# Rescheduling of head rotation, softmax steps and convolution taps, PE warm-up transposes, and finer-grained output stores

A Trainium2 kernel in raw Bass, reviewed for correctness before it was run.

## The reference

~~~python
import jax, jax.numpy as jnp
from jax import lax
import numpy as np
D_MODEL = 2048
BATCH = 1
SEQ = 256
DEPTH = 1
N_HEADS = 16
N_KV_HEADS = 4
HEAD_DIM = D_MODEL // N_HEADS
GROUP = N_HEADS // N_KV_HEADS
Q_BLOCK = 128
ROPE_THETA = 10000.0
AXIS_DIM = HEAD_DIM // 2
GRID_W = 64
CONV_WIDTH = D_MODEL // 2
CONV_KERNEL = 31
D_FF = 4 * D_MODEL
PLE_DIM = 256
N_BRANCHES = 2
EPS = 1e-6
Q_W = N_HEADS * HEAD_DIM
KV_W = N_KV_HEADS * HEAD_DIM
IN_W = 2 * CONV_WIDTH + Q_W + 2 * KV_W + N_BRANCHES * D_MODEL
kernel_name = "hybrid_conformer_gqa_axial_gated_encoder_block"
def rms_norm(x, g):
    xf = x.astype(jnp.float32)
    y = xf * lax.rsqrt(jnp.mean(xf * xf, axis=-1, keepdims=True) + EPS)
    return (y * g.astype(jnp.float32)).astype(x.dtype)
def layer_norm(x, g, b):
    xf = x.astype(jnp.float32)
    mu = jnp.mean(xf, axis=-1, keepdims=True)
    xc = xf - mu
    y = xc * lax.rsqrt(jnp.mean(xc * xc, axis=-1, keepdims=True) + EPS)
    return (y * g.astype(jnp.float32) + b.astype(jnp.float32)).astype(x.dtype)
def rope_half(x, ang):
    n = ang.shape[-1]
    cos = jnp.cos(ang)[None, :, None, :].astype(x.dtype)
    sin = jnp.sin(ang)[None, :, None, :].astype(x.dtype)
    x1, x2 = x[..., :n], x[..., n:]
    return jnp.concatenate([x1 * cos - x2 * sin, x2 * cos + x1 * sin], axis=-1)
def axial_rope(x, ang_row, ang_col):
    return jnp.concatenate([rope_half(x[..., :AXIS_DIM], ang_row),
                            rope_half(x[..., AXIS_DIM:], ang_col)], axis=-1)
def conformer_branch(u_a, u_b, w_dw, ln_g, ln_b, w_proj):
    u = u_a * jax.nn.sigmoid(u_b)
    u = lax.conv_general_dilated(
        u, w_dw[:, None, :].astype(u.dtype), window_strides=(1,),
        padding=[(CONV_KERNEL // 2, CONV_KERNEL // 2)],
        dimension_numbers=("NWC", "WIO", "NWC"),
        feature_group_count=CONV_WIDTH)
    u = jax.nn.silu(layer_norm(u, ln_g, ln_b))
    return u @ w_proj
def attention_branch(q, k, v, q_g, k_g, w_proj):
    B, S, _ = q.shape
    rows = S // GRID_W
    row = jnp.repeat(jnp.arange(rows, dtype=jnp.int32), GRID_W)
    col = jnp.tile(jnp.arange(GRID_W, dtype=jnp.int32), rows)
    inv_freq = ROPE_THETA ** (-jnp.arange(0, AXIS_DIM, 2, dtype=jnp.float32) / AXIS_DIM)
    ang_row = row.astype(jnp.float32)[:, None] * inv_freq[None, :]
    ang_col = col.astype(jnp.float32)[:, None] * inv_freq[None, :]
    q = q.reshape(B, S, N_HEADS, HEAD_DIM)
    k = k.reshape(B, S, N_KV_HEADS, HEAD_DIM)
    v = v.reshape(B, S, N_KV_HEADS, HEAD_DIM)
    q = axial_rope(rms_norm(q, q_g), ang_row, ang_col)
    k = axial_rope(rms_norm(k, k_g), ang_row, ang_col)
    n_blk = S // Q_BLOCK
    qb = q.reshape(B, n_blk, Q_BLOCK, N_KV_HEADS, GROUP, HEAD_DIM)
    qb = qb.transpose(1, 0, 3, 4, 2, 5)
    kt = k.transpose(0, 2, 1, 3)
    vt = v.transpose(0, 2, 1, 3)
    scale = HEAD_DIM ** -0.5
    def one_block(qblk):
        s = jnp.einsum("bkgqd,bksd->bkgqs", qblk, kt).astype(jnp.float32) * scale
        pr = jax.nn.softmax(s, axis=-1).astype(vt.dtype)
        return jnp.einsum("bkgqs,bksd->bkgqd", pr, vt)
    o = lax.map(one_block, qb)
    o = o.transpose(1, 0, 4, 2, 3, 5).reshape(B, S, Q_W)
    return o @ w_proj
def setup_inputs(seed: int = 0) -> dict:
    key = jax.random.key(seed)
    ks = jax.random.split(key, 24)
    f32 = jnp.float32
    def nrm(k, shape, scale):
        return jax.random.normal(k, shape, f32) * scale
    def gain(k, shape):
        return 1.0 + 0.02 * jax.random.normal(k, shape, f32)
    return {
        "x": nrm(ks[0], (BATCH, SEQ, D_MODEL), 1.0),
        "p": nrm(ks[1], (DEPTH, BATCH, SEQ, PLE_DIM), 1.0),
        "norm_mix": gain(ks[2], (DEPTH, D_MODEL)),
        "w_in": nrm(ks[3], (DEPTH, D_MODEL, IN_W), D_MODEL ** -0.5),
        "w_dw": nrm(ks[4], (DEPTH, CONV_KERNEL, CONV_WIDTH), CONV_KERNEL ** -0.5),
        "conv_ln_g": gain(ks[5], (DEPTH, CONV_WIDTH)),
        "conv_ln_b": nrm(ks[6], (DEPTH, CONV_WIDTH), 0.02),
        "w_conv_proj": nrm(ks[7], (DEPTH, CONV_WIDTH, D_MODEL), CONV_WIDTH ** -0.5),
        "q_norm": gain(ks[8], (DEPTH, HEAD_DIM)),
        "k_norm": gain(ks[9], (DEPTH, HEAD_DIM)),
        "w_attn_proj": nrm(ks[10], (DEPTH, Q_W, D_MODEL), Q_W ** -0.5),
        "w_out": nrm(ks[11], (DEPTH, D_MODEL, D_MODEL), D_MODEL ** -0.5),
        "norm_ffn": gain(ks[12], (DEPTH, D_MODEL)),
        "w_ff1": nrm(ks[13], (DEPTH, D_MODEL, D_FF), D_MODEL ** -0.5),
        "w_ff2": nrm(ks[14], (DEPTH, D_FF, D_MODEL), D_FF ** -0.5),
        "norm_ple": gain(ks[15], (DEPTH, D_MODEL)),
        "w_ple_gate": nrm(ks[16], (DEPTH, D_MODEL, D_MODEL), D_MODEL ** -0.5),
        "w_ple_proj": nrm(ks[17], (DEPTH, PLE_DIM, D_MODEL), PLE_DIM ** -0.5),
        "norm_final": gain(ks[18], (D_MODEL,)),
    }
def reference(x, p, norm_mix, w_in, w_dw, conv_ln_g, conv_ln_b, w_conv_proj,
              q_norm, k_norm, w_attn_proj, w_out, norm_ffn, w_ff1, w_ff2,
              norm_ple, w_ple_gate, w_ple_proj, norm_final):
    split_at = list(np.cumsum([CONV_WIDTH, CONV_WIDTH, Q_W, KV_W, KV_W, D_MODEL]))
    for i in range(DEPTH):
        h = rms_norm(x, norm_mix[i])
        z = h @ w_in[i]
        c_a, c_b, q, k, v, g_c, g_a = jnp.split(z, split_at, axis=-1)
        y_c = conformer_branch(c_a, c_b, w_dw[i], conv_ln_g[i], conv_ln_b[i], w_conv_proj[i])
        y_a = attention_branch(q, k, v, q_norm[i], k_norm[i], w_attn_proj[i])
        merged = jax.nn.sigmoid(g_c) * y_c + jax.nn.sigmoid(g_a) * y_a
        x = x + merged @ w_out[i]
        h = rms_norm(x, norm_ffn[i])
        x = x + jnp.square(jax.nn.relu(h @ w_ff1[i])) @ w_ff2[i]
        gate = jax.nn.sigmoid(rms_norm(x, norm_ple[i]) @ w_ple_gate[i])
        x = x + gate * (p[i] @ w_ple_proj[i])
    return rms_norm(x, norm_final)
_drawn_inputs = setup_inputs
def setup_inputs(seed=0):
    import zlib
    import numpy as np
    out = dict(_drawn_inputs(seed))
    spreads = {}
    factors = {'norm_mix': 7.076,
     'conv_ln_g': 28.752,
     'conv_ln_b': 29.118,
     'q_norm': 8.0,
     'k_norm': 8.0,
     'norm_ffn': 9.369,
     'norm_ple': 200.0,
     'norm_final': 22.427,
     'p': 8.0,
     'w_ple_gate': 8.0,
     'w_ple_proj': 8.0}
    for name, (base, spread) in spreads.items():
        noise = np.random.default_rng([zlib.crc32(name.encode()), seed]).standard_normal(out[name].shape)
        drawn = base * np.exp(spread * noise) if base else spread * noise
        out[name] = __import__('jax').numpy.asarray(drawn.astype(out[name].dtype))
    for name, factor in factors.items():
        out[name] = (out[name] * factor).astype(out[name].dtype)
    return out
~~~

## The kernel before

This version passed the check below.

Parts that the change does not touch are left out, as marked.

~~~python
import concourse.bass as bass
from concourse import mybir
from contextlib import ExitStack
P = 128
T = 256
TT = T // P
D = 2048
KT = D // P
COLS = 512
NB = D // COLS
HD = 128
KVH = 4
GROUP = COLS // HD
CW = D // 2
CT_TILES = CW // P
TAPS = 31
FF_QUARTERS = 4
PLE = 256
EPS = 1e-6
RING = 4
CHUNK_KT = 2
CHUNK = CHUNK_KT * COLS
LAG = RING - 1
IN_A, IN_B, IN_Q, IN_K, IN_V, IN_GC, IN_GA = 0, 2, 4, 8, 9, 10, 14
JOBS = [("b", 0, 0), ("a", 0, 0), ("b", 1, 0), ("a", 1, 0), ("k", 0, 0), ("v", 0, 0)]
# ... lines 26 to 39 left out
START = [0]
for job in JOBS:
    START.append(START[-1] + chunks_of(job[0]))
FIRST = {}
for number, job in enumerate(JOBS):
    FIRST.setdefault(job[0], number)
LOOP_JOBS = 2 * NB
LOOP_FIRST = FIRST["ff1"] + 1
LOOP_COUNT = FF_QUARTERS - 1
LOOP_END = LOOP_FIRST + LOOP_JOBS * LOOP_COUNT
LOOP_CHUNKS = START[LOOP_FIRST + LOOP_JOBS] - START[LOOP_FIRST]
UNITS = KVH * TT
UNIT_JOB = FIRST["q"] + 3
def turned(j):
    kind, _, quarter = JOBS[j]
    return kind in ("a", "k", "q", "conv_proj", "out", "ff1") or (kind == "ff2" and quarter == FF_QUARTERS - 1)
def squared_sums(j):
    kind, _, quarter = JOBS[j]
    return kind in ("out", "ple_gate") or (kind == "ff2" and quarter == FF_QUARTERS - 1)
STEPS = [[] for _ in range(START[-1] + 2 * LAG)]
for j, (kind, _, _) in enumerate(JOBS):
    end = START[j + 1] - 1
    if kind in ("k", "q"):
        for at, step in ((0, "squares0"), (1, "squares1"), (2, "drain"), (3, "rotate0"), (4, "rotate1"), (6, "turn")):
            STEPS[end + at].append((step, j))
        continue
    STEPS[end].append(("drain", j))
    if squared_sums(j):
        STEPS[end + 1].append(("row_squares", j))
    if turned(j):
        STEPS[end + 3].append(("turn", j))
STEPS[START[0] + 4].append(("rms", 0))
STEPS[START[FIRST["ff1"]] + 3].append(("rms", 1))
STEPS[START[FIRST["ple_proj"]] + 3].append(("rms", 2))
for u in range(UNITS):
    for at, step in ((4, "scores"), (5, "scale"), (7, "probs"), (9, "values")):
        STEPS[START[UNIT_JOB + u] + at].append((step, u))
NORM_START = START[FIRST["attn_proj"]] + 5
for at, step in ((0, "conv_sum"), (3, "mean"), (5, "square_sum"), (8, "variance"), (11, "silu"), (13, "channels")):
    STEPS[NORM_START + at].append((step, 0))
STEPS[START[FIRST["out"] + 1] + 5].append(("turn_p", 0))
TURN, SPLIT = {}, {}
for steps in STEPS:
    for step in steps:
        if step[0] in ("turn", "probs", "values", "turn_p"):
            TURN[step] = len(TURN)
            if step[0] in ("values", "turn_p") or (step[0] == "turn" and JOBS[step[1]][0] not in ("a", "k", "q")):
                SPLIT[step] = len(SPLIT)
X_PARTS = {0: 1, 2: 2, 4: 3}
X_TURNS = {0: 2, 2: 3}
VECS_AT = 4
VEC = {"norm_mix": (0, KT), "norm_ffn": (KT, KT), "norm_ple": (2 * KT, KT),
       "ln_g": (3 * KT, CT_TILES), "ln_b": (3 * KT + CT_TILES, CT_TILES)}
VECS = 3 * KT + 2 * CT_TILES
TAP_ORDER = [TAPS // 2] + [k for k in range(TAPS) if k != TAPS // 2]
TAP_RUN = 4
TAP_COUNT = TAPS * CT_TILES
TAPS_PER_CHUNK = 2
TAP_START = START[2] + 6
X_SQUARES = [TT * NB + which * TT * NB + (TT * GROUP * (1 + KVH) if which else 0) for which in range(4)]
def after(value, per_round, i):
    return value if i is None else value + i * per_round
def program(nc, x, p, norm_mix, w_in, w_dw, conv_ln_g, conv_ln_b, w_conv_proj, q_norm, k_norm,
            w_attn_proj, w_out, norm_ffn, w_ff1, w_ff2, norm_ple, w_ple_gate, w_ple_proj,
            norm_final, rope_cos, rope_sin, out):
    f32, f32r, bf16 = mybir.dt.float32, mybir.dt.float32r, mybir.dt.bfloat16
    ALU, ACT, AX = mybir.AluOpType, mybir.ActivationFunctionType, mybir.AxisListType
    weights = {"attn_proj": w_attn_proj, "conv_proj": w_conv_proj, "out": w_out,
               "ple_proj": w_ple_proj, "ple_gate": w_ple_gate}
    in_job = {"a": IN_A, "b": IN_B, "q": IN_Q, "k": IN_K, "v": IN_V, "gate_conv": IN_GC, "gate_attn": IN_GA}
    top = [nc.sbuf_base + 31 & ~31]
    def place(name, shape, dt=f32, at=None):
        size = 2 if dt == bf16 else 4
        for s in shape[1:]:
            size *= s
# ... lines 115 to 177 left out
    with ctx:
        def sem(name):
            return ctx.enter_context(nc.semaphore(name))
        sums = ctx.enter_context(nc.psum_tensor("sums", [P, 2, TT, COLS], f32))
        turn_ps = ctx.enter_context(nc.psum_tensor("turn_ps", [P, NB * T], f32))
        score_ps = ctx.enter_context(nc.psum_tensor("score_ps", [P, GROUP * T], f32))
# ... lines 184 to 195 left out
        x_high = sem("x_high")
        x_low = sem("x_low")
        tables_ready = sem("tables_ready")
        high_ready = sem("high_ready")
        low_ready = sem("low_ready")
        chunk_used = sem("chunk_used")
        drained = [sem("drained0"), sem("drained1")]
        sig_ready = sem("sig_ready")
        relu_ready = sem("relu_ready")
        q_ready = sem("q_ready")
        turn_done = sem("turn_done")
        turn_high = sem("turn_high")
        turn_moved = sem("turn_moved")
        squares_done = sem("squares_done")
        mean_ready = sem("mean_ready")
        head_mean = sem("head_mean")
        head_ready = sem("head_ready")
        factor_ready = sem("factor_ready")
        var_ready = sem("var_ready")
# ... lines 215 to 242 left out
        def _(sp):
            x_v = x[0].rearrange("(t p) n -> p t n", p=P)
            def load_x(n):
                cols = slice(n * COLS, (n + 1) * COLS)
                sp.dma_start(x_nat[:, :, cols], x_v[:, :, cols]).then_inc(x_loaded[n], 16)
            def load_tables():
                for name, src in (("norm_ffn", norm_ffn), ("norm_ple", norm_ple), ("ln_g", conv_ln_g),
                                  ("ln_b", conv_ln_b)):
                    at, count = VEC[name]
                    sp.dma_start(vec_nat[at:at + count, :], src[0].rearrange("(r n) -> r n", n=P))\
                      .then_inc(vecs_loaded, 16)
                sp.dma_start(taps_nat[:, :], w_dw[0]).then_inc(vecs_loaded, 16)
                sp.dma_start(cos_nat[:, :, :], rope_cos.rearrange("(t p) n -> p t n", p=P)).then_inc(rope_loaded, 16)
                sp.dma_start(sin_nat[:, :, :], rope_sin.rearrange("(t p) n -> p t n", p=P)).then_inc(rope_loaded, 16)
                sp.dma_start(gain_nat[:, 0, :], q_norm.broadcast_to([P, HD])).then_inc(rope_loaded, 16)
                sp.dma_start(gain_nat[:, 1, :], k_norm.broadcast_to([P, HD])).then_inc(rope_loaded, 16)
            def load(j, n, i=None):
                kind, b, quarter = JOBS[j]
                c = START[j] + n
                if c >= RING:
                    sp.wait_ge(low_ready, after(c - RING + 1, LOOP_CHUNKS, i))
                row, col = n * CHUNK_KT * P, b * COLS
                if kind in in_job:
                    src = w_in[0, row:row + CHUNK_KT * P, (in_job[kind] + b) * COLS:(in_job[kind] + b + 1) * COLS]
                elif kind == "ff1":
                    col = after(quarter * D + col, D, i)
                    src = w_ff1[0, row:row + CHUNK_KT * P, bass.ds(col, COLS)]
                elif kind == "ff2":
                    row = after(quarter * D + row, D, i)
                    src = w_ff2[0, bass.ds(row, CHUNK_KT * P), col:col + COLS]
                else:
                    src = weights[kind][0, row:row + CHUNK_KT * P, col:col + COLS]
                sp.dma_start(raw[:, c % RING, :].rearrange("p (t n) -> p t n", t=CHUNK_KT),
                             src.rearrange("(t p) n -> p t n", p=P)).then_inc(raw_loaded[c % RING], 16)
            load_x(0)
            for j in range(LOOP_FIRST):
                for n in range(chunks_of(JOBS[j][0])):
                    load(j, n)
                    if START[j] + n < NB - 1:
                        load_x(n + 1)
                    if START[j] + n == RING:
                        load_tables()
                if j == FIRST["attn_proj"]:
                    sp.wait_ge(turn_moved, TURN["values", UNITS - 1] + 1)
                    sp.dma_start(x_nat[:, :, :], x_v).then_inc(again_loaded, 16)
                if j == FIRST["conv_proj"]:
                    sp.wait_ge(conv_normed, 1)
                    sp.dma_start(p_nat[:, :, :], p[0, 0].rearrange("(t p) n -> p t n", p=P)).then_inc(p_loaded, 16)
                if j == FIRST["ff1"]:
                    wait_drained(sp, FIRST["out"] - 1)
                    sp.dma_start(final_gain[:, :], norm_final.rearrange("(a n) -> a n", a=1).broadcast_to([P, D]))\
                      .then_inc(gain_loaded, 16)
            with sp.Fori(0, LOOP_COUNT) as i:
                for j in range(LOOP_FIRST, LOOP_FIRST + LOOP_JOBS):
                    for n in range(chunks_of(JOBS[j][0])):
                        load(j, n, i)
            for j in range(LOOP_END, len(JOBS)):
                for n in range(chunks_of(JOBS[j][0])):
                    load(j, n)
            out_v = out[0].rearrange("(t p) n -> p t n", p=P)
            for t in range(TT):
                for half, ready in ((0, out_high), (1, out_low)):
                    cols = slice(half * CW, (half + 1) * CW)
                    sp.wait_ge(ready, t + 1)
                    sp.dma_start(out_v[:, t, cols], x_nat[:, t, cols]).then_inc(out_stored, 16)
            sp.wait_ge(out_stored, 16 * 2 * TT)
        @block.gpsimd
        def _(pool):
            pool.memset(ident[:, :], 0.0).then_inc(ident_made, 1)
            pool.memset(mean_w[:, :], 1.0 / CW).then_inc(ident_made, 1)
            pool.wait_ge(ident_made, 2)
            pool.affine_select(out=ident[:, :], in_=ident[:, :], compare_op=ALU.not_equal, fill=1.0,
                               base=0, pattern=[[-1, P]], channel_multiplier=1).then_inc(ident_made, 1)
            pool.memset(minus_half[:, :], -0.5).then_inc(ident_made, 1)
            pool.wait_ge(ident_made, 4)
            def rms(which, toks=slice(0, TT)):
                means[0] += 1
                pool.wait_ge(mean_ready, means[0])
# ... lines 321 to 324 left out
            for n in range(1 + KVH):
                pool.wait_ge(squares_done, X_SQUARES[0] + TT * GROUP * (n + 1))
                pool.tensor_scalar(head_ms[:, :], head_sq[:, :], 1.0 / HD, EPS, ALU.mult, ALU.add).then_inc(head_mean, 1)
                pool.wait_ge(head_mean, n + 1)
                pool.tensor_tensor(head_rstd[:, :], head_ms[:, :], minus_half[:, :], ALU.pow).then_inc(head_ready, 1)
# ... lines 330 to 340 left out
        def _(pe):
            def transposes(dst, src):
# ... lines 343 to 346 left out
                return last
            def begin_turn(step, i=None):
                if TURN[step]:
                    pe.wait_ge(turn_moved, after(TURN[step], NB, i))
            def turn(j, i=None):
                kind, n, _ = JOBS[j]
                cols = slice(n * COLS, (n + 1) * COLS)
                begin_turn(("turn", j), i)
                if kind in ("k", "q"):
                    pe.wait_ge(q_ready, j - FIRST["k"] + 1 - (kind == "q"))
                else:
                    wait_drained(pe, j, i)
                src = {"a": glu[:, :, :], "k": q_nat[:, :, :], "q": q_nat[:, :, :], "conv_proj": gate_c[:, :, cols],
                       "out": x_nat[:, :, cols], "ff1": squared[:, :, :], "ff2": x_nat[:, :, cols]}[kind]
                transposes(turn_ps, src).then_inc(turn_done, 1)
            def scores(u):
                g, t = divmod(u, TT)
                pe.wait_ge(turn_moved, TURN["turn", FIRST["q"] + g] + 1)
                if u:
                    pe.wait_ge(exp_ready, u)
# ... lines 367 to 370 left out
            def turn_probs(u):
# ... lines 372 to 377 left out
                last.then_inc(turn_done, 1)
            def values(u):
                begin_turn(("values", u))
                wait_drained(pe, FIRST["v"])
                for s in range(TT):
                    last = pe.matmul(turn_ps[:, 0:COLS], v_nat[:, s, u // TT * HD:(u // TT + 1) * HD],
# ... lines 384 to 415 left out
            def products(j, i=None):
# ... lines 417 to 462 left out
                for t in range(TT if by_chunk < count else 0):
                    for n in range(by_chunk, count):
                        if t == 0:
                            pe.wait_ge(low_ready, START[j] + n + 1)
                        last = three_passes(n, [t])
                    last.then_inc(tile_done, 1)
            def turn_x(n):
                pe.wait_ge(x_loaded[n], 16)
                if n >= 2:
                    pe.wait_ge(x_low, n - 1)
                transposes((turn_ps, score_ps)[n % 2], x_nat[:, :, n * COLS:(n + 1) * COLS]).then_inc(x_turned, 1)
            def turn_vectors():
                pe.wait_ge(vecs_loaded, 16 * len(VEC))
                pe.transpose(sums[:, 1, 0, P:P + VECS], vec_nat[:, :], ident[0:VECS, 0:VECS])
                for ct in range(CT_TILES):
                    last = pe.transpose(sums[:, 1, 1, ct * 32:ct * 32 + TAPS], taps_nat[:, ct * P:(ct + 1) * P],
                                        ident[0:TAPS, 0:TAPS])
                last.then_inc(vecs_turned, 1)
            pe.wait_ge(ident_made, 3)
            turn_x(0)
            pe.wait_ge(mix_loaded, 16)
            pe.transpose(sums[:, 1, 0, 0:KT], vec_nat[0:KT, :], ident[0:KT, 0:KT]).then_inc(vecs_turned, 1)
            turn_x(1)
            for j in range(LOOP_FIRST):
                products(j)
            with pe.Fori(0, LOOP_COUNT) as i:
                for j in range(LOOP_FIRST, LOOP_FIRST + LOOP_JOBS):
                    products(j, i)
            for j in range(LOOP_END, len(JOBS)):
                products(j)
        def gain_of(kt, name):
            return vecs[:, VEC[name][0] + kt:VEC[name][0] + kt + 1]
        def stationary_of(step):
            what, m = step
            if what == "values":
                toks = slice(m % TT * P, (m % TT + 1) * P)
                heads = slice(m // TT * GROUP, (m // TT + 1) * GROUP)
# ... lines 500 to 511 left out
        def _(act):
            squares = [0]
            def square(src, total, scale=1.0):
                if squares[0] >= 2:
                    act.wait_ge(squares_done, squares[0] - 1)
# ... lines 517 to 519 left out
            def sum_squares(which, n):
                for t in range(TT):
                    square(x_nat[:, t, n * COLS:(n + 1) * COLS], sum_sq[:, which, t, n:n + 1])
            def drain(j, i=None):
                kind, n, quarter = JOBS[j]
                cols = slice(n * COLS, (n + 1) * COLS)
                src = sums[:, j % 2]
                which = {"ff1": 1, "ple_gate": 2}.get(kind, 0)
                if kind in ("b", "k", "v", "q", "gate_conv", "gate_attn", "ff1", "ple_proj", "ple_gate"):
                    wait_used(act, START[j + 1] - 1, i)
                    if kind != "ple_proj" and n == 0:
                        act.wait_ge(rstd_ready, which + 1)
# ... lines 532 to 537 left out
                if kind in ("k", "q"):
                    if kind == "q":
                        act.wait_ge(turn_done, TURN["turn", j - 1 if n else FIRST["k"]] + 1)
                    act.wait_ge(factor_ready, j - FIRST["k"] + 1 - (kind == "q"))
                    for t in range(TT):
                        for h in range(GROUP):
# ... lines 544 to 562 left out
                if kind == "ple_proj":
                    act.activation(ple_out[:, n, :, :], src, ACT.Copy).then_inc(drained[j % 2], 1)
                if kind == "ple_gate":
                    if n:
# ... lines 567 to 570 left out
            def head_squares(j, t):
                wait_used(act, START[j + 1] - 1)
                if JOBS[j][0] == "k":
                    act.wait_ge(rstd_ready, 1)
                for h in range(GROUP):
                    at = t * GROUP + h
                    square(sums[:, j % 2, t, h * HD:(h + 1) * HD], head_sq[:, at:at + 1], rstd[:, 0, t:t + 1])
            def move(step, i=None):
                act.wait_ge(turn_done, after(TURN[step] + 1, NB, i))
                if step not in SPLIT:
                    what, m = step
                    if what == "probs":
                        dst = probs_t[:, :, :].rearrange("p s n -> p (s n)")
                    else:
# ... lines 585 to 587 left out
                        dst = dst.rearrange("p k t -> p (k t)")
                    act.activation(dst, turn_ps[:, :], ACT.Copy).then_inc(turn_moved, 1)
                    return
                hi, _, gain = stationary_of(step)
# ... lines 592 to 599 left out
            def exponentials(u):
                act.wait_ge(bias_ready, u + 1)
                if u:
                    act.wait_ge(turn_done, TURN["probs", u - 1] + 1)
                for h in range(GROUP):
                    last = act.activation(probs[:, h, :], score_ps[:, h * T:(h + 1) * T], ACT.Exp,
# ... lines 606 to 613 left out
            def after_chunk(c, i=None):
                for what, m in STEPS[c - LAG] if c >= LAG else []:
                    if what == "drain":
                        drain(m, i)
                    if what in ("turn", "probs", "values", "turn_p"):
                        move((what, m), i)
                    if what == "squares0":
                        head_squares(m, 0)
                    if what == "squares1":
                        head_squares(m, 1)
                    if what == "row_squares":
                        wait_drained(act, m)
                        sum_squares({"out": 1, "ff2": 2, "ple_gate": 3}[JOBS[m][0]], JOBS[m][1])
                    if what == "scores":
                        exponentials(m)
                    if what == "scale":
                        scale_probs(m)
                    if what == "mean":
                        act.wait_ge(centred, 1)
                        act.activation(glu_t[:, :, :], conv[:, :, :], ACT.Square).then_inc(conv_sq, 1)
                    if what == "variance":
                        act.wait_ge(var_ready, 1)
                        act.activation(ln_factor[:, :], ln_factor[:, :], ACT.Sqrt).then_inc(root_ready, 1)
# ... lines 637 to 642 left out
                    if what == "channels":
                        act.wait_ge(silu_ready, 1)
                        act.activation(c_hi[:, :, :], conv[:, :, :], ACT.Copy).then_inc(chan_high, 1)
            def split_high(j, n, i=None):
                c = START[j] + n
                act.wait_ge(raw_loaded[c % RING], after(16 * (c // RING + 1), 16 * LOOP_CHUNKS // RING, i))
                if c >= RING:
                    wait_used(act, c - RING, i)
                act.activation(w_hi[:, c % RING, :], raw[:, c % RING, :], ACT.Copy).then_inc(high_ready, 1)
                if c in X_PARTS:
                    x_high_parts(X_PARTS[c])
                if c == VECS_AT + LAG:
                    act.wait_ge(vecs_turned, 2)
                    act.activation(vecs[:, KT:VECS], sums[:, 1, 0, P + KT:P + VECS], ACT.Copy).then_inc(vecs_ready, 1)
                    act.activation(taps[:, :, 0:TAPS], sums[:, 1, 1, 0:CT_TILES * 32]
                                   .rearrange("p (c k) -> p c k", k=32)[:, :, 0:TAPS], ACT.Copy).then_inc(vecs_ready, 1)
                if NB <= c < 2 * NB:
                    sum_squares(0, c - NB)
                after_chunk(c, i)
            def x_high_parts(n):
                act.wait_ge(x_turned, n + 1)
                src = (turn_ps, score_ps)[n % 2]
                for kt in range(NB):
                    last = act.activation(a_hi[:, n * NB + kt, :], src[:, kt * T:(kt + 1) * T], ACT.Copy,
                                          scale=gain_of(n * NB + kt, "norm_mix"))
                last.then_inc(x_high, 1)
            act.dma_start(vec_nat[0:KT, :], norm_mix[0].rearrange("(r n) -> r n", n=P)).then_inc(mix_loaded, 16)
            act.wait_ge(vecs_turned, 1)
            act.activation(vecs[:, 0:KT], sums[:, 1, 0, 0:KT], ACT.Copy).then_inc(vecs_ready, 1)
            act.wait_ge(vecs_ready, 1)
            x_high_parts(0)
            for j in range(LOOP_FIRST):
                for n in range(chunks_of(JOBS[j][0])):
                    split_high(j, n)
            with act.Fori(0, LOOP_COUNT) as i:
                for j in range(LOOP_FIRST, LOOP_FIRST + LOOP_JOBS):
# ... lines 679 to 683 left out
            last_job, last_block = len(JOBS) - 1, NB - 1
            wait_drained(act, last_job - 1)
            for t in range(TT):
                act.wait_ge(tile_done, t + 1)
                act.activation(ple_sig[:, t, :], sums[:, last_job % 2, t, :], ACT.Sigmoid, scale=rstd[:, 2, t:t + 1])\
                   .then_inc(sig_ready, 1)
                wait_drained(act, last_job + 2 * t)
                square(x_nat[:, t, last_block * COLS:], sum_sq[:, 3, t, last_block:NB])
                act.wait_ge(rstd_ready, 4 + t)
                act.activation(x_nat[:, t, 0:CW], x_nat[:, t, 0:CW], ACT.Copy, scale=rstd[:, 3, t:t + 1])\
                   .then_inc(out_high, 1)
        @block.vector
        def _(dve):
            steps = [0]
            def settle(ins):
                steps[0] += 1
                ins.then_inc(vector_step, 1)
                dve.wait_ge(vector_step, steps[0])
            def mean_squares(which, toks=slice(0, TT)):
                settle(dve.tensor_reduce(mean_sq[:, which, toks], sum_sq[:, which, toks, :], AX.X, ALU.add))
                dve.tensor_scalar(mean_sq[:, which, toks], mean_sq[:, which, toks], 1.0 / D, EPS, ALU.mult, ALU.add)\
                   .then_inc(mean_ready, 1)
            def rotate_partners(j):
# ... lines 707 to 709 left out
                for t in range(TT):
# ... lines 711 to 713 left out
                    for s in range(2):
                        last = dve.tensor_tensor(dst[:, :, :, s, :], src[:, :, :, 1 - s, :],
                                                 table[:, :, s, :].unsqueeze(1).to_broadcast([P, GROUP, 2, HD // 4]),
                                                 ALU.mult)
                settle(last)
            def rotate_own(j):
                which = int(JOBS[j][0] == "k")
                for t in range(TT):
                    src = q_nat[:, t, :].rearrange("p (h d) -> p h d", h=GROUP)
                    last = dve.tensor_tensor(src, src, rope_c[which][:, t, :].unsqueeze(1).to_broadcast([P, GROUP, HD]),
                                             ALU.mult)
                settle(last)
                dve.tensor_tensor(q_nat[:, :, :], q_nat[:, :, :], rotated[:, :, :], ALU.add).then_inc(q_ready, 1)
            def drain(j, i=None):
                kind, n, quarter = JOBS[j]
                cols = slice(n * COLS, (n + 1) * COLS)
                src = sums[:, j % 2]
                done = drained[j % 2]
                if kind in ("a", "attn_proj", "conv_proj", "out", "ff2"):
                    wait_used(dve, START[j + 1] - 1, i)
                if kind == "a":
                    wait_drained(dve, j - 1)
                    dve.wait_ge(rstd_ready, 1)
                    if n:
                        dve.wait_ge(turn_done, TURN["turn", j - 2] + 1)
                    for t in range(TT):
                        last = dve.scalar_tensor_tensor(out=glu[:, t, :], in0=src[:, t, :], scalar=rstd[:, 0, t:t + 1],
                                                        in1=glu_sig[:, t, :], op0=ALU.mult, op1=ALU.mult)
                    last.then_inc(done, 1)
                if kind == "attn_proj":
                    if n == 0:
                        wait_drained(dve, FIRST["attn_proj"] - 1)
                        wait_drained(dve, FIRST["attn_proj"] - 2)
                    dve.tensor_tensor(gate_a[:, :, cols], src, gate_a[:, :, cols], ALU.mult).then_inc(done, 1)
                if kind == "conv_proj":
                    settle(dve.tensor_tensor(gate_c[:, :, cols], src, gate_c[:, :, cols], ALU.mult))
                    dve.tensor_tensor(gate_c[:, :, cols], gate_c[:, :, cols], gate_a[:, :, cols], ALU.add)\
                       .then_inc(done, 1)
                if kind == "out":
                    if n == 0:
                        dve.wait_ge(again_loaded, 16)
                    dve.tensor_tensor(x_nat[:, :, cols], src, x_nat[:, :, cols], ALU.add).then_inc(done, 1)
                if kind == "ff2":
                    dve.tensor_tensor(x_nat[:, :, cols], src, x_nat[:, :, cols], ALU.add).then_inc(done, 1)
                if kind == "ff1":
                    dve.wait_ge(relu_ready, after(quarter * NB + n + 1, NB, i))
                    dve.wait_ge(turn_done, after(TURN["turn", j], NB, i))
                    for t in range(TT):
                        last = dve.scalar_tensor_tensor(out=squared[:, t, :], in0=src[:, t, :],
                                                        scalar=rstd[:, 1, t:t + 1], in1=relu[:, t, :],
                                                        op0=ALU.mult, op1=ALU.mult)
                    last.then_inc(done, 1)
                if kind == "ple_gate":
                    dve.wait_ge(sig_ready, n + 1)
                    wait_drained(dve, FIRST["ple_proj"] + n)
                    settle(dve.tensor_tensor(ple_sig[:, :, :], ple_sig[:, :, :], ple_out[:, n, :, :], ALU.mult))
                    dve.tensor_tensor(x_nat[:, :, cols], x_nat[:, :, cols], ple_sig[:, :, :], ALU.add).then_inc(done, 1)
            def move(step, i=None):
                hi, lo, gain = stationary_of(step)
                src = turn_view(hi)
                dve.wait_ge(turn_high, after(SPLIT[step] + 1, NB, i))
                if gain:
                    for kt in range(NB):
# ... lines 777 to 788 left out
            def reciprocals(u):
                dve.wait_ge(exp_ready, u + 1)
                dve.reciprocal(exp_rec[:, :], exp_sum[:, :]).then_inc(rec_ready, 1)
            def tap(m):
                run, at = divmod(m, TAPS * TAP_RUN)
                k, ct = TAP_ORDER[at // TAP_RUN], run * TAP_RUN + at % TAP_RUN
                if at == 0:
                    dve.wait_ge(turn_moved, TURN["turn", 1 + 2 * run] + 1)
                shift = k - TAPS // 2
                lo, hi = max(0, -shift), min(T, T - shift)
                factor = taps[:, ct, k:k + 1]
                if at < TAP_RUN:
                    dve.tensor_scalar(conv[:, ct, :], glu_t[:, ct, :], factor, None, ALU.mult).then_inc(tap_done, 1)
                    return
                dve.wait_ge(tap_done, m - TAP_RUN + 1)
                dve.scalar_tensor_tensor(out=conv[:, ct, lo:hi], in0=glu_t[:, ct, lo + shift:hi + shift], scalar=factor,
                                         in1=conv[:, ct, lo:hi], op0=ALU.mult, op1=ALU.add).then_inc(tap_done, 1)
            def after_chunk(c, i=None):
                for what, m in STEPS[c - LAG] if c >= LAG else []:
                    if what == "drain":
                        drain(m, i)
                    if (what, m) in SPLIT:
                        move((what, m), i)
                    if what == "rms":
                        dve.wait_ge(squares_done, X_SQUARES[m])
                        mean_squares(m)
                    if what == "rotate0":
                        rotate_partners(m)
                    if what == "rotate1":
                        rotate_own(m)
                    if what == "scores":
                        biases(m)
                    if what == "scale":
                        reciprocals(m)
                    if what == "conv_sum":
                        dve.wait_ge(tap_done, TAP_COUNT)
                        dve.tensor_reduce(chan_sum[:, :], conv[:, :, :].rearrange("p c t -> p t c"), AX.X, ALU.add)\
                           .then_inc(conv_summed, 1)
                    if what == "mean":
                        dve.wait_ge(stat_done, 1)
                        mean = score_ps[:, 0:T].unsqueeze(1).to_broadcast([P, CT_TILES, T])
                        dve.tensor_tensor(conv[:, :, :], conv[:, :, :], mean, ALU.subtract).then_inc(centred, 1)
# ... lines 831 to 834 left out
                    if what == "variance":
# ... lines 836 to 840 left out
                        factor = ln_factor[:, :].unsqueeze(1).to_broadcast([P, CT_TILES, T])
                        dve.tensor_tensor(conv[:, :, :], conv[:, :, :], factor, ALU.mult).then_inc(conv_normed, 1)
                    if what == "channels":
                        dve.wait_ge(chan_high, 1)
                        dve.tensor_tensor(c_lo[:, :, :], conv[:, :, :], c_hi[:, :, :].bitcast(f32), ALU.subtract)\
                           .then_inc(chan_ready, 1)
            def split_low(j, n, i=None):
                c = START[j] + n
                dve.wait_ge(high_ready, after(c + 1, LOOP_CHUNKS, i))
                dve.tensor_tensor(w_lo[:, c % RING, :], raw[:, c % RING, :], w_hi[:, c % RING, :].bitcast(f32),
                                  ALU.subtract).then_inc(low_ready, 1)
                if c in X_PARTS:
                    x_low_parts(X_PARTS[c])
                if c == START[1]:
                    rope_tables()
                after_chunk(c, i)
                if c >= TAP_START:
                    for m in range((c - TAP_START) * TAPS_PER_CHUNK,
                                   min((c - TAP_START + 1) * TAPS_PER_CHUNK, TAP_COUNT)):
                        tap(m)
            def rope_tables():
                dve.wait_ge(rope_loaded, 64)
                for which in range(2):
                    dve.tensor_tensor(rope_c[which][:, :, :], cos_nat[:, :, :],
                                      gain_nat[:, which, :].unsqueeze(1).to_broadcast([P, TT, HD]), ALU.mult)
                    gain = gain_nat[:, which, :].rearrange("p (a s f) -> p a s f", a=2, s=2)
                    for t in range(TT):
                        sine = sin_nat[:, t, :].rearrange("p (a s f) -> p a s f", a=2, s=2)
                        dst = rope_s[which][:, t, :].rearrange("p (a s f) -> p a s f", a=2, s=2)
                        for s in range(2):
                            last = dve.tensor_tensor(dst[:, :, s, :], sine[:, :, s, :], gain[:, :, 1 - s, :], ALU.mult)
                last.then_inc(tables_ready, 1)
                dve.wait_ge(tables_ready, 1)
# ... lines 874 to 900 left out
            last_job, last_block = len(JOBS) - 1, NB - 1
            last_cols = slice(last_block * COLS, D)
            for t in range(TT):
                dve.wait_ge(sig_ready, NB + t)
                settle(dve.tensor_tensor(ple_sig[:, t, :], ple_sig[:, t, :], ple_out[:, last_block, t, :], ALU.mult))
                dve.tensor_tensor(x_nat[:, t, last_cols], x_nat[:, t, last_cols], ple_sig[:, t, :], ALU.add)\
                   .then_inc(drained[last_job % 2], 1)
                dve.wait_ge(squares_done, X_SQUARES[3] - TT + t + 1)
                mean_squares(3, slice(t, t + 1))
                dve.wait_ge(rstd_ready, 4 + t)
                dve.tensor_scalar(x_nat[:, t, CW:CW + COLS], x_nat[:, t, CW:CW + COLS], rstd[:, 3, t:t + 1], None,
                                  ALU.mult)
                dve.scalar_tensor_tensor(out=x_nat[:, t, last_cols], in0=x_nat[:, t, last_cols],
                                         scalar=rstd[:, 3, t:t + 1], in1=final_gain[:, last_cols],
                                         op0=ALU.mult, op1=ALU.mult).then_inc(out_low, 1)
INPUTS = ["x", "p", "norm_mix", "w_in", "w_dw", "conv_ln_g", "conv_ln_b", "w_conv_proj", "q_norm", "k_norm",
          "w_attn_proj", "w_out", "norm_ffn", "w_ff1", "w_ff2", "norm_ple", "w_ple_gate", "w_ple_proj", "norm_final"]
def rope_constants():
    import numpy as np
    grid, theta, axis = 64, 10000.0, HD // 2
    freq = np.float32(theta) ** (-np.arange(0, axis, 2, dtype=np.float32) / np.float32(axis))
# ... lines 922 to 927 left out
def kernel(**inputs):
# ... lines 929 to 935 left out
    for name, a in [(n, inputs[n]) for n in INPUTS] + [("rope_cos", cos), ("rope_sin", sin)]:
        a = np.ascontiguousarray(a)
        arrays[f"in_{name}"] = a
        args.append(nc.dram_tensor(f"in_{name}", a.shape, mybir.dt.from_np(a.dtype), kind="ExternalInput").ap())
    args.append(nc.dram_tensor("out_0", (1, T, D), mybir.dt.from_np(np.dtype("float32")), kind="ExternalOutput").ap())
# ... lines 941 to 944 left out
~~~

## The change

The change smooths the per-chunk load on the engines of a hand-scheduled encoder block. The final rotation add becomes its own step two chunks later, and the softmax is spread over separate exp, sums and scale steps. A table, `TAPS_AT`, gives a chunk one convolution tap where the Vector engine is busy, and two or three where it is not. At the start, dummy transposes keep the PE array active while inputs arrive and the `norm_mix` load moves to the SP queue; at the end, the output leaves in 512-column pieces as soon as each is scaled.

~~~diff
--- before.py
+++ after.py
@@ -59,9 +59,10 @@
 STEPS = [[] for _ in range(START[-1] + 2 * LAG)]
 for j, (kind, _, _) in enumerate(JOBS):
     end = START[j + 1] - 1
     if kind in ("k", "q"):
-        for at, step in ((0, "squares0"), (1, "squares1"), (2, "drain"), (3, "rotate0"), (4, "rotate1"), (6, "turn")):
+        for at, step in ((0, "squares0"), (1, "squares1"), (2, "drain"), (3, "rotate0"), (4, "rotate1"), (6, "rotate2"),
+                         (8, "turn")):
             STEPS[end + at].append((step, j))
         continue
     STEPS[end].append(("drain", j))
     if squared_sums(j):
@@ -71,9 +72,9 @@
 STEPS[START[0] + 4].append(("rms", 0))
 STEPS[START[FIRST["ff1"]] + 3].append(("rms", 1))
 STEPS[START[FIRST["ple_proj"]] + 3].append(("rms", 2))
 for u in range(UNITS):
-    for at, step in ((4, "scores"), (5, "scale"), (7, "probs"), (9, "values")):
+    for at, step in ((4, "scores"), (5, "exp"), (6, "sums"), (7, "scale"), (9, "probs"), (11, "values")):
         STEPS[START[UNIT_JOB + u] + at].append((step, u))
 NORM_START = START[FIRST["attn_proj"]] + 5
 for at, step in ((0, "conv_sum"), (3, "mean"), (5, "square_sum"), (8, "variance"), (11, "silu"), (13, "channels")):
     STEPS[NORM_START + at].append((step, 0))
@@ -93,10 +94,14 @@
 VECS = 3 * KT + 2 * CT_TILES
 TAP_ORDER = [TAPS // 2] + [k for k in range(TAPS) if k != TAPS // 2]
 TAP_RUN = 4
 TAP_COUNT = TAPS * CT_TILES
-TAPS_PER_CHUNK = 2
 TAP_START = START[2] + 6
+TAPS_AT = [range(0)] * START[-1]
+for c in range(TAP_START, START[-1]):
+    done = TAPS_AT[c - 1].stop
+    busy = any(step[0] in ("rotate0", "rotate1", "rotate2", "scores", "values") for step in STEPS[c - LAG])
+    TAPS_AT[c] = range(done, min(done + (1 if busy else 3 if c % 3 == 0 else 2), TAP_COUNT))
 X_SQUARES = [TT * NB + which * TT * NB + (TT * GROUP * (1 + KVH) if which else 0) for which in range(4)]
 def after(value, per_round, i):
     return value if i is None else value + i * per_round
 def program(nc, x, p, norm_mix, w_in, w_dw, conv_ln_g, conv_ln_b, w_conv_proj, q_norm, k_norm,
@@ -201,8 +206,9 @@
         chunk_used = sem("chunk_used")
         drained = [sem("drained0"), sem("drained1")]
         sig_ready = sem("sig_ready")
         relu_ready = sem("relu_ready")
+        own_ready = sem("own_ready")
         q_ready = sem("q_ready")
         turn_done = sem("turn_done")
         turn_high = sem("turn_high")
         turn_moved = sem("turn_moved")
@@ -273,8 +279,9 @@
                 else:
                     src = weights[kind][0, row:row + CHUNK_KT * P, col:col + COLS]
                 sp.dma_start(raw[:, c % RING, :].rearrange("p (t n) -> p t n", t=CHUNK_KT),
                              src.rearrange("(t p) n -> p t n", p=P)).then_inc(raw_loaded[c % RING], 16)
+            sp.dma_start(vec_nat[0:KT, :], norm_mix[0].rearrange("(r n) -> r n", n=P)).then_inc(mix_loaded, 16)
             load_x(0)
             for j in range(LOOP_FIRST):
                 for n in range(chunks_of(JOBS[j][0])):
                     load(j, n)
@@ -300,13 +307,13 @@
                 for n in range(chunks_of(JOBS[j][0])):
                     load(j, n)
             out_v = out[0].rearrange("(t p) n -> p t n", p=P)
             for t in range(TT):
-                for half, ready in ((0, out_high), (1, out_low)):
-                    cols = slice(half * CW, (half + 1) * CW)
-                    sp.wait_ge(ready, t + 1)
+                for n, ready, count in ((0, out_high, 1), (2, out_low, 1), (1, out_high, 2), (3, out_low, 2)):
+                    cols = slice(n * COLS, (n + 1) * COLS)
+                    sp.wait_ge(ready, t * 2 + count)
                     sp.dma_start(out_v[:, t, cols], x_nat[:, t, cols]).then_inc(out_stored, 16)
-            sp.wait_ge(out_stored, 16 * 2 * TT)
+            sp.wait_ge(out_stored, 16 * NB * TT)
         @block.gpsimd
         def _(pool):
             pool.memset(ident[:, :], 0.0).then_inc(ident_made, 1)
             pool.memset(mean_w[:, :], 1.0 / CW).then_inc(ident_made, 1)
@@ -477,12 +484,17 @@
                 for ct in range(CT_TILES):
                     last = pe.transpose(sums[:, 1, 1, ct * 32:ct * 32 + TAPS], taps_nat[:, ct * P:(ct + 1) * P],
                                         ident[0:TAPS, 0:TAPS])
                 last.then_inc(vecs_turned, 1)
+            def warm_up(count):
+                for n in range(count):
+                    pe.transpose(sums[:, 0, n // NB % TT, n % NB * P:(n % NB + 1) * P], ident[:, :], ident[:, :])
             pe.wait_ge(ident_made, 3)
-            turn_x(0)
+            warm_up(12)
             pe.wait_ge(mix_loaded, 16)
             pe.transpose(sums[:, 1, 0, 0:KT], vec_nat[0:KT, :], ident[0:KT, 0:KT]).then_inc(vecs_turned, 1)
+            turn_x(0)
+            warm_up(12)
             turn_x(1)
             for j in range(LOOP_FIRST):
                 products(j)
             with pe.Fori(0, LOOP_COUNT) as i:
@@ -623,9 +635,9 @@
                         head_squares(m, 1)
                     if what == "row_squares":
                         wait_drained(act, m)
                         sum_squares({"out": 1, "ff2": 2, "ple_gate": 3}[JOBS[m][0]], JOBS[m][1])
-                    if what == "scores":
+                    if what == "exp":
                         exponentials(m)
                     if what == "scale":
                         scale_probs(m)
                     if what == "mean":
@@ -665,9 +677,8 @@
                 for kt in range(NB):
                     last = act.activation(a_hi[:, n * NB + kt, :], src[:, kt * T:(kt + 1) * T], ACT.Copy,
                                           scale=gain_of(n * NB + kt, "norm_mix"))
                 last.then_inc(x_high, 1)
-            act.dma_start(vec_nat[0:KT, :], norm_mix[0].rearrange("(r n) -> r n", n=P)).then_inc(mix_loaded, 16)
             act.wait_ge(vecs_turned, 1)
             act.activation(vecs[:, 0:KT], sums[:, 1, 0, 0:KT], ACT.Copy).then_inc(vecs_ready, 1)
             act.wait_ge(vecs_ready, 1)
             x_high_parts(0)
@@ -689,10 +700,12 @@
                    .then_inc(sig_ready, 1)
                 wait_drained(act, last_job + 2 * t)
                 square(x_nat[:, t, last_block * COLS:], sum_sq[:, 3, t, last_block:NB])
                 act.wait_ge(rstd_ready, 4 + t)
-                act.activation(x_nat[:, t, 0:CW], x_nat[:, t, 0:CW], ACT.Copy, scale=rstd[:, 3, t:t + 1])\
-                   .then_inc(out_high, 1)
+                for n in range(2):
+                    cols = slice(n * COLS, (n + 1) * COLS)
+                    act.activation(x_nat[:, t, cols], x_nat[:, t, cols], ACT.Copy, scale=rstd[:, 3, t:t + 1])\
+                       .then_inc(out_high, 1)
         @block.vector
         def _(dve):
             steps = [0]
             def settle(ins):
@@ -721,9 +734,11 @@
                 for t in range(TT):
                     src = q_nat[:, t, :].rearrange("p (h d) -> p h d", h=GROUP)
                     last = dve.tensor_tensor(src, src, rope_c[which][:, t, :].unsqueeze(1).to_broadcast([P, GROUP, HD]),
                                              ALU.mult)
-                settle(last)
+                last.then_inc(own_ready, 1)
+            def rotate_sum(j):
+                dve.wait_ge(own_ready, j - FIRST["k"] + 1 - (JOBS[j][0] == "q"))
                 dve.tensor_tensor(q_nat[:, :, :], q_nat[:, :, :], rotated[:, :, :], ALU.add).then_inc(q_ready, 1)
             def drain(j, i=None):
                 kind, n, quarter = JOBS[j]
                 cols = slice(n * COLS, (n + 1) * COLS)
@@ -815,11 +830,13 @@
                     if what == "rotate0":
                         rotate_partners(m)
                     if what == "rotate1":
                         rotate_own(m)
+                    if what == "rotate2":
+                        rotate_sum(m)
                     if what == "scores":
                         biases(m)
-                    if what == "scale":
+                    if what == "sums":
                         reciprocals(m)
                     if what == "conv_sum":
                         dve.wait_ge(tap_done, TAP_COUNT)
                         dve.tensor_reduce(chan_sum[:, :], conv[:, :, :].rearrange("p c t -> p t c"), AX.X, ALU.add)\
@@ -853,12 +870,10 @@
                     x_low_parts(X_PARTS[c])
                 if c == START[1]:
                     rope_tables()
                 after_chunk(c, i)
-                if c >= TAP_START:
-                    for m in range((c - TAP_START) * TAPS_PER_CHUNK,
-                                   min((c - TAP_START + 1) * TAPS_PER_CHUNK, TAP_COUNT)):
-                        tap(m)
+                for m in TAPS_AT[c]:
+                    tap(m)
             def rope_tables():
                 dve.wait_ge(rope_loaded, 64)
                 for which in range(2):
                     dve.tensor_tensor(rope_c[which][:, :, :], cos_nat[:, :, :],
@@ -908,9 +923,9 @@
                 dve.wait_ge(squares_done, X_SQUARES[3] - TT + t + 1)
                 mean_squares(3, slice(t, t + 1))
                 dve.wait_ge(rstd_ready, 4 + t)
                 dve.tensor_scalar(x_nat[:, t, CW:CW + COLS], x_nat[:, t, CW:CW + COLS], rstd[:, 3, t:t + 1], None,
-                                  ALU.mult)
+                                  ALU.mult).then_inc(out_low, 1)
                 dve.scalar_tensor_tensor(out=x_nat[:, t, last_cols], in0=x_nat[:, t, last_cols],
                                          scalar=rstd[:, 3, t:t + 1], in1=final_gain[:, last_cols],
                                          op0=ALU.mult, op1=ALU.mult).then_inc(out_low, 1)
 INPUTS = ["x", "p", "norm_mix", "w_in", "w_dw", "conv_ln_g", "conv_ln_b", "w_conv_proj", "q_norm", "k_norm",
~~~

## The check

The check is the build for the chip, then a run in the instruction-level simulator with its race detector on. The run must end, and the outputs must be finite and agree with the reference within bounds. The ways it can end:

A. it passes
B. a data race: two accesses to the same memory (SBUF, PSUM or DRAM) that nothing orders, a PSUM bank conflict among them
C. a semaphore race: a wait that different increments can meet, or an increment or clear that is not ordered with a wait and can change what the wait sees
D. deadlock or hang: instructions wait on each other for ever, whether the build finds the cycle, the simulator stops, or the run times out
E. NaN or inf turns up in an output or on the way
F. wrong values: finite, but they differ from the reference by more than the check allows
G. a read of memory that was never written or still holds another tile's data, or an access out of bounds
H. the build refuses the kernel: no space, an operand or instruction that the hardware rules do not allow, or a check of the builder such as low-precision accumulation
I. the chip stops the program with an error

## The review, before the run

Chunk numbers below assume eight chunks per input-projection job and 18 such jobs. That gives `START[18]` = 144, the first `attn_proj` job.

**Tap schedule.** This is the riskiest arithmetic. `conv_sum` sits at step 149, so DVE runs it at chunk 152, before that chunk's own taps. It waits `tap_done >= TAP_COUNT` = 248 on the engine that issues the taps. Any tap left after chunk 151 would hang it.
- Rotations make these chunks busy: 45, 46, 48, 61, 62, 64, 69, 70, 72, 77, 78, 80, 85, 86, 88.
- Scores fall on 79+8u and values on 86+8u. The union with the rotations is 30 busy chunks.
- Chunks 22 to 151 number 130, so 100 are not busy. Of the 43 multiples of three, 10 are busy, which leaves 33.
- Capacity is 30·1 + 67·2 + 33·3 = 263, and the 248th tap lands at chunk 145, where the old schedule also ended. Safe by 15 taps.
- `TAPS_AT[c - 1].stop` starts at 0 and stays at 248 afterwards, so loop and tail chunks get empty ranges.
- Each accumulating tap still waits `m - TAP_RUN + 1`, so accumulation order is unchanged.

**Rotation split.** `rotate_own` now increments `own_ready`, and `rotate_sum` waits `j - FIRST["k"] + 1 - (q)`. That is 1 for k and 2 to 5 for the q jobs, against one increment each.
- `rotated` is still settled in `rotate_partners`.
- The next write of `q_nat` is the ACT drain ten chunks after `end`. It waits `turn_done` for the previous turn, which waits `q_ready`. The chain also protects `rotated` until the next job.

**Turn at `end + 8`.** This shares a step with the next q job's `squares0` or the next job's `drain`. The turn is appended first, so ACT moves it first.
- q2 turns at 79, q3 at 87. Unit 0 has scores 76, probs 81, values 83. Unit 1 has scores 84, probs 89, values 91.
- The relative order of turns, probs and values is as before, so the `TURN` and `SPLIT` numbering stays coherent.
- PE at step 89 waits for a move ACT makes at chunk 90. That needs PE use only through 86 for the split, and the same step's drain needs 87. No cycle.
- Unit 6, the first to need q3, scores at 124.

**Softmax chain.** `biases` runs at chunk s+3, `exponentials` at s+4, `reciprocals` at s+5, `scale_probs` at s+6, and PE's probs turn is step s+5. Every wait points at an earlier chunk or an engine not blocked on the waiter.
- `score_ps` reuse is held by `pe.wait_ge(exp_ready, u)`; `probs` reuse by `turn_done` of the previous probs.
- Values 7 is step 139, before `attn_proj` at 144. The `x_nat` reload still waits its `turn_moved`.

**Warm-up.** Two calls of twelve transposes each write `sums[:, 0, 0]` and `sums[:, 0, 1]`, two whole banks that nothing reads before job 0. The mix vector is in `sums[:, 1, 0]`, a different bank, so ACT's read does not collide.
- Repeated PE writes are in program order: the Trainium skill's PSUM page says matmuls start and complete in order.
- Stale written-bits do not matter if job 0 starts its group with a clearing matmul, as later jobs on that bank must.
- `ident` is guarded by `ident_made >= 3`.

**Mix load.** It still posts 16 on `mix_loaded`, and PE waits for it before the transpose. No PE/ACT cycle arises from placing `turn_x(0)` later.

**Output.** ACT increments `out_high` twice per t and DVE increments `out_low` twice per t. SP waits `t * 2 + count`, giving 1 to 4. Eight DMAs post 128, matching `16 * NB * TT`. Columns are disjoint and each piece is signalled by its last writer.

**Numerics.** Operations and operand order are unchanged; only timing moves.

**Least trusted.** Omitted placements could alias buffers whose lifetimes grew by two chunks, and the unsynchronised warm-up overwrites rely on PE order. The visible semaphore chains cover the first; accumulating matmuls already rely on the second.

Chances: A 0.89, B 0.04, C 0.01, D 0.03, E 0.005, F 0.01, G 0.005, H 0.01, I 0.00.

Forecast: A.

## The result

The version passed the check.

## Which parts matter

Each of these was run through the same check:

- the change without its part at lines 63 to 75 (from `for at, step in ((0, "squares0"), (1, "squares1"), (2, "drain"), (3, "`) of the kernel before: deadlocked ("DeadlockException: Deadlock detected! / simulate(): machine quiescent with 55 timeline(s) still parked — deadlock: /   core 0 I-1341: parked on SemWait { wait: SyncWait { sync_type: semaphore, id: 133, ant_name: Some("squares_done"), wait_mode: sem_ge_imm, wait_value: Some(24), wait_reg: None }, receive_overhead_ns: 35 }")
- the change without its part at lines 277 to 485 (from `load_x(0)`) of the kernel before: deadlocked ("DeadlockException: Deadlock detected! / simulate(): machine quiescent with 39 timeline(s) still parked — deadlock: /   core 0 I-118: parked on SemWait { wait: SyncWait { sync_type: semaphore, id: 122, ant_name: Some("low_ready"), wait_mode: sem_ge_imm, wait_value: Some(1), wait_reg: None }, receive_overhead_ns: 0 }")

## Why

The version passed. Two runs with a part left out show where the change hangs together. The rest below is counted from the code.

**Step names and handlers.** The change renames entries in `STEPS` and moves the engine code to match. DVE runs the final add only on "rotate2", ACT runs `exponentials` only on "exp", and DVE runs `reciprocals` only on "sums".

With the `STEPS` part left out, the new handlers stayed but nothing listed those names. `rotate_sum` was never called, so `q_ready` never rose. PE's turn of job k waits `q_ready` for 1, and that turn precedes the products of the first q job. ACT's move of that turn then waits for `turn_done`, which stops ACT before the first q job's head squares.

The reported wait, `squares_done` at 24, fits this. `X_SQUARES[0]` is 8, the k job adds 8, and Pool's next trip (n = 1) wants 8 + 16 = 24. The message does not name the waiting engine.

**The mix load.** The change takes the `norm_mix` load out of ACT and puts it in SP ahead of `load_x(0)`.

With the SP and PE part left out, neither engine issued it. In code order:
- PE does `turn_x(0)`, then stops at `pe.wait_ge(mix_loaded, 16)`.
- ACT stops at `act.wait_ge(vecs_turned, 1)`, ahead of every weight split.
- DVE stops in `x_low_parts(0)`, which waits for `x_high`, ahead of its first `split_low`.
- SP loads chunks 0 to 3, then at chunk 4 waits `low_ready` for 4 − 4 + 1 = 1.

The message reports `low_ready` at 1.

That part also held the output waits. With ACT now incrementing `out_high` twice per t, the old wait of `t + 1` would at t = 0 release a 1024-column store after 512 of its columns were scaled, and at t = 1 could be met before any of that tile's were. The deadlock came first, so this was not run. In the whole change the waits are `t * 2 + count`, and eight stores give 16 * NB * TT = 128.

**Distances kept.** The add moved from step +4 to +6 and the k/q turn from +6 to +8, so PE still asks two steps after the step that supplies it. DVE makes the add at chunk end + 9. ACT's split there needs chunk end + 5 used, which lies behind PE at step end + 8. For softmax, scale moved from +5 to +7 and probs from +7 to +9, again two apart.

**Own-product ordering.** `settle` gave way to `own_ready`: one increment per job, with waits of 1 for k and 2 to 5 for the q jobs. The add therefore follows the products it reads.

**Tap capacity.** On eight chunks per job and 18 jobs before `attn_proj`, chunks 22 to 151 allow 30 + 134 + 99 = 263 taps against 248. DVE waits for all 248 at chunk 152, and DVE itself issues them. At a flat two per quiet chunk the table would give 30 + 200 = 230 and DVE would wait on itself. That variant was not run.

**Warm-up.** The transposes write only `sums[:, 0]`, while the mix vector goes to `sums[:, 1, 0]`, so ACT's early read uses another bank.

No run isolates the tap table, `own_ready`, the warm-up or the finer stores. The pass shows that they work together with the rest, not which of them is tight.

## On a chip

The pass does not show that the warm-up transposes raise the PE clock on a chip. The Trainium skill's page "TensorE: Matmul & The Clock Gate" says transpose mode does not count as PE-busy in the same way, so that gain is open. Whether the rescheduling saves time is shown by nothing here.

## The review in hindsight

The forecast was right. The steps that decided it were counts: 263 taps of room against 248, `own_ready` from 1 to 5, `out_high` and `out_low` from 1 to 4, and each softmax wait placed at an earlier chunk or on an engine not blocked on the waiter.

There is one small slip. The review says the next write of `q_nat` comes "ten chunks after `end`". Counted in steps (ACT runs a step three chunks later), that holds between neighbouring q jobs. After k, the v job lies between, so the gap is 18 steps. The `turn_done` wait protects both cases.

The two left-out runs broke on links that the review treated briefly. It noted that the mix load "still posts 16" without saying that ACT's removal made SP the only issuer. It followed each new step's timing, but did not list every new name against its handler.

## What to carry to other kernels

When a schedule table and the code that dispatches on its names change together, match every name to a handler on each engine that needs it. The run with the table part left out deadlocked because the moved handlers were never reached. When a load moves between engines, check that exactly one engine still issues it, and follow its semaphore through every engine downstream. The reported wait may sit several engines away from the missing increment, as `low_ready` did here.
